# A change to a kernel

A Trainium2 kernel in raw Bass. Each change is traced through the code before it is run; then its result is given, and at the end why.

## The inputs

From the reference program:

~~~python
D_MODEL = 2048
BATCH = 1
SEQ = 512
DEPTH = 2
DEC_BATCH = 8
DEC_SEQ = 1
PAST_LEN = 512
PAGE_SIZE = 128
N_META = 16
NORM_EPS = 1e-6
POOL_WIDTH = D_MODEL // 2
POOL_WINDOWS = (2, 4, 8, 16)
POOL_GROUP = POOL_WIDTH // len(POOL_WINDOWS)
POOL_CTX = max(POOL_WINDOWS) - 1
ATTN_WIDTH = D_MODEL // 2
DA_HEADS = 8
DA_VDIM = ATTN_WIDTH // DA_HEADS
DA_QKDIM = DA_VDIM // 2
DA_SCALE = DA_QKDIM ** -0.5
ROT_DIM = DA_QKDIM // 4
ROPE_THETA = 500000.0
LAMBDA_INIT = 0.8 - 0.6 * math.exp(-0.3 * 0)
Q_BLOCK = 128
EVEN_SPLITS = [POOL_WIDTH, 2 * POOL_WIDTH, 2 * POOL_WIDTH + ATTN_WIDTH,
               2 * POOL_WIDTH + 2 * ATTN_WIDTH, 2 * POOL_WIDTH + 3 * ATTN_WIDTH]
EVEN_IN = 2 * POOL_WIDTH + 4 * ATTN_WIDTH
GLA_HEADS = 4
GLA_KW = D_MODEL // 2
GLA_VW = D_MODEL
GLA_KDIM = GLA_KW // GLA_HEADS
GLA_VDIM = GLA_VW // GLA_HEADS
GLA_RANK = 16
GLA_TAU = 16.0
GLA_CHUNK = 64
ODD_SPLITS = [GLA_KW, 2 * GLA_KW, 2 * GLA_KW + GLA_VW, 2 * GLA_KW + 2 * GLA_VW]
~~~

The reference program's inputs, by name, type and shape:

~~~text
x_prompt: float32 [1, 512, 2048]
x_sample: float32 [8, 1, 2048]
cache_k: float32 [40, 128, 8, 128]
cache_v: float32 [40, 128, 8, 128]
state_pool: float32 [8, 15, 1024]
state_gla: float32 [8, 4, 256, 512]
page_table: int32 [8, 4]
meta_tokens: float32 [16, 2048]
pre_norm_0: float32 [2048]
post_norm_0: float32 [2048]
w_in_0: float32 [2048, 6144]
pool_w_0: float32 [4, 256, 256]
pool_scale_0: float32 [1024]
lambda_q1_0: float32 [64]
lambda_k1_0: float32 [64]
lambda_q2_0: float32 [64]
lambda_k2_0: float32 [64]
subln_0: float32 [128]
w_out_0: float32 [2048, 2048]
pre_norm_1: float32 [2048]
post_norm_1: float32 [2048]
w_in_1: float32 [2048, 6160]
gla_wa2_1: float32 [16, 1024]
gla_ba_1: float32 [1024]
gla_norm_1: float32 [512]
w_out_1: float32 [2048, 2048]
~~~

## The kernel

This version passes the check below. Parts that the changes do not touch are left out, as marked.

~~~python
from contextlib import ExitStack
import numpy as np
import concourse.bass as bass
from concourse import mybir
F32 = mybir.dt.float32
F32R = mybir.dt.float32r
I32 = mybir.dt.int32
ALU = mybir.AluOpType
ACT = mybir.ActivationFunctionType
AX = mybir.AxisListType
P = 128
D = 2048
KT = D // P
HC = KT // 2
META, SEQ, NB = 16, 512, 8
TP = META + SEQ
T = TP + NB
TH = T // 2
TT = 4
TAIL = TP - TT * P
TB = T - TT * P
EPS = 1e-6
NH, PAIRS = 8, 4
PAGE, NPG = 128, 4
SCALE = 64 ** -0.5
LAM_INIT = 0.2
CTX = 15
GH, GK, GV, RANK, TAU = 4, 256, 512, 16, 16.0
# ... lines 29 to 36 left out
class Signal:
    def __init__(self, sem, phases, by=1):
        self.sem, self.by, self.start, self.names, start = sem, by, {}, {}, 0
        for phase, names, times in phases:
            self.start[phase], self.names[phase] = start, list(names)
            start += len(names) * times
        self.total = start * by
    def at(self, phase, name, i=0):
        names = self.names[phase]
        return self.sem, (i * len(names) + (self.start[phase] + names.index(name) + 1)) * self.by
    def before(self, phase, name, i=0):
        names = self.names[phase]
        return self.sem, (i * len(names) + (self.start[phase] + names.index(name))) * self.by
PAIR_TILES = ["qA", "kA", "qB", "kB", "vA", "gA", "vB", "gB", "u0", "u1", "p0", "p1"]
PAIR_PLAN = {
# ... lines 52 to 68 stand in the diff
HEAD_OPS = [x for s in range(24) for x in HEAD_PLAN.get(s, "").split()]
PAIR_JOBS = [x for x in PAIR_OPS if x not in [f"S{t}{h}" for t in range(5) for h in "AB"]]
HEAD_JOBS = [x for x in HEAD_OPS if x[0] != "B"]
JOBS = {"pair": PAIR_JOBS, "head": HEAD_JOBS}
# ... lines 73 to 79 stand in the diff
N_HEAD = N_LR + 1
N_OUT1 = N_HEAD + len(HEAD_TILES) * GH
N_END = N_OUT1 + KT
X_IN0, X_OUT0, X_IN1, X_OUT1 = 0, KT, 2 * KT, 3 * KT
def constants():
# ... lines 85 to 93 left out
    pos = np.concatenate([np.arange(TP), np.full(NB, 512)]).astype(np.float64)
# ... lines 95 to 114 left out
def build(nc, A, O, n_both, n_first, n_second):
    y_prompt, y_sample, k_prompt, v_prompt, pool_prompt, gla_prompt, k_sample, v_sample, pool_sample, gla_sample = O
    ctx = ExitStack()
    with ctx:
# ... lines 119 to 128 left out
        mix = sb("mix", [P, KT, T])
# ... lines 130 to 135 left out
        tz = sb("tz", [P, 2, TH])
        te = sb("te", [P, 2, TH])
# ... lines 138 to 168 left out
        full = Signal(s_full, [("pair", PAIR_JOBS, PAIRS), ("head", HEAD_JOBS, GH)])
# ... lines 170 to 173 left out
        def freed_back(phase, job, i):
            sig = free_a if job in BY_ACT[phase] else free_d
            names = sig.names[phase]
            return sig.sem, i * len(names) + (sig.start[phase] + names.index(job) + 1 - len(names))
        def bank_of(phase, job):
            return scratch[JOBS[phase].index(job) % 2]
        class Chain:
            def __init__(self, sem, eng):
                self.sem, self.eng, self.base, self.n, self.i, self.per = sem, eng, 0, 0, None, 0
            def enter(self, i, per):
                self.base += self.n
                self.n, self.i, self.per = 0, i, per
            def leave(self, times):
                assert self.n == self.per, (self.n, self.per)
                self.base += self.per * times
                self.n, self.i = 0, None
            def link(self, ins):
                self.mark(ins)
                self.eng.wait_ge(self.sem, self.value())
# ... lines 193 to 197 left out
        sig = lambda name, *phases, by=1: Signal(sem(name), phases, by)
        score_ready = sig("scores_ready", ("pair", SCORES, PAIRS))
        max_ready = sig("max_ready", ("pair", ATTN, PAIRS))
        exp_done = sig("exp_done", ("credit", "a", 1), ("pair", ATTN, PAIRS))
        pd_ready = sig("pd_ready", ("pair", ATTN, PAIRS))
# ... lines 203 to 209 stand in the diff
        s_qb = [sem("s_qb0"), sem("s_qb1")]
        s_kv = [sem("s_kv0"), sem("s_kv1")]
        s_prod, s_kred = sem("s_prod"), sem("s_kred")
# ... lines 213 to 222 left out
        dq_ready = sig("dq_ready", ("head", chunks, GH))
        dec_ready = sig("decays_ready", ("head", chunks, GH))
        fac_ready = sig("factors_ready", ("head", chunks, GH))
        ed_exp = sig("ed_exp", ("head", chunks[1:], GH))
        ed_ready = sig("ed_ready", ("head", chunks[1:], GH))
# ... lines 228 to 309 left out
        eps, one = stat[:, 0:1], stat[:, 1:2]
# ... lines 311 to 330 left out
        def _(sp):
# ... lines 332 to 338 left out
            sp.dma_start(both[:], A["both"]).then_inc(s_const, 16)
# ... lines 340 to 343 left out
            for name, r, n in (("pre_norm_0", PRE0, 16), ("post_norm_0", POST0, 16), ("pre_norm_1", PRE1, 16),
                               ("post_norm_1", POST1, 16), ("pool_scale_0", PSC, 8), ("gla_ba_1", BA, 8),
                               ("gla_norm_1", GN, 4), ("subln_0", SUBG, 1)):
                sp.dma_start(rows[r:r + n, :], A[name].rearrange("(k p) -> k p", p=P)).then_inc(s_const, 16)
            load(0, 0, w_in0, pair_col(0, 0))
            load(0, 1, w_in0, pair_col(0, 0))
            sp.dma_start(pool_sample[:, 0:CTX - 1, :], A["state_pool"][:, 1:CTX, :]).then_inc(s_store, 16)
            sp.wait_ge(s_xd, 10)
            sp.wait_ge(s_xa, 10)
            sp.dma_start(h_dram[0].rearrange("k p t -> p k t"), mix[:]).then_inc(s_hst, 16)
            sp.wait_ge(s_rstd, 1)
            sp.wait_ge(s_cols, 1)
            sp.dma_start(first[:], A["first"]).then_inc(s_c0, 16)
            sp.dma_start(pages[:], A["page_table"].rearrange("b (o n) -> o (b n)", o=1)).then_inc(s_c0, 16)
            for i, name in enumerate(("lambda_q1_0", "lambda_k1_0", "lambda_q2_0", "lambda_k2_0")):
                sp.dma_start(lam4[:, i, :], A[name].rearrange("(o n) -> o n", o=1).to_broadcast([P, 64])).then_inc(s_c0, 16)
# ... lines 360 to 382 left out
            sp.dma_start(lower[:], A["lower"]).then_inc(s_c1, 16)
# ... lines 384 to 412 left out
        def _(pool):
# ... lines 414 to 418 left out
            def accumulate(r, j, k):
# ... lines 420 to 422 left out
                else:
                    pool.wait_ge(s_acc, r * KT + k)
                    pool.tensor_tensor(acc_of[r][:], acc_of[r][:], sq_of[j], ALU.add).then_inc(s_acc, 1)
# ... lines 426 to 430 left out
            def pair(g):
                for s in range(24):
                    lo(24 * g + s + 2, (s + 2) % 4)
                    for b in range(2 * (s - 11), 2 * (s - 10)) if 11 <= s < 15 else ():
                        pool.wait_ge(s_kv[b % 2], 512 * g + 64 * (b // 2 + 1))
                        pool.wait_ge(s_qb[b % 2], 64 * g + 16 * (b // 2 + 1))
                        pool.tensor_tensor(kv[b % 2][:], kv[b % 2][:], qb[b % 2][:, None, :].to_broadcast([P, NPG, 2 * P]),
                                           ALU.mult).then_inc(s_prod, 1)
# ... lines 439 to 453 left out
            for k in range(KT):
                pool.wait_ge(s_yt, k + 1)
                pool.wait_ge(s_hld[k % 2], 16 * (k // 2 + 1))
                pool.tensor_tensor(mix[:, k, :], mix[:, k, :], hbuf[:, k % 2, :], ALU.add).then_inc(s_hn, 1)
# ... lines 458 to 469 left out
            for k in range(KT):
                pool.wait_ge(s_yt, KT + k + 1)
                pool.wait_ge(s_hld[k % 2], 16 * (KT // 2 + k // 2 + 1))
                pool.tensor_tensor(mix[:, k, :], mix[:, k, :], hbuf[:, k % 2, :], ALU.add).then_inc(s_hn, 1)
        @block.scalar
        def _(act):
            chain = Chain(s_a, act)
# ... lines 477 to 480 left out
            def square(r, j, k, src, ready=None):
                act.wait_ge(s_acc, r * KT + k - 1) if not (isinstance(k, int) and r * KT + k < 2) else None
                act.activation(sq_of[j] if src.shape[1] == T else (tz, te)[j][:], src, ACT.Square).then_inc(s_sq, 1)
            def finish_rms(r):
                act.wait_ge(s_ss, r + 1)
                chain.link(act.activation(rstd[:], score2[:, :, 0:TH], ACT.Ln, scale=1.0 / D, bias=eps))
                act.activation(rstd[:], rstd[:], ACT.Exp, scale=-0.5).then_inc(s_rstd, 1)
# ... lines 488 to 492 left out
            for i in range(1, 20, 2):
# ... lines 494 to 496 left out
                act.copy(mix[:, 4 * kq:4 * kq + 4, tt * P:tt * P + w],
# ... lines 498 to 501 left out
            for k in range(KT):
                act.activation(xhi[:, k, :], mix[:, k, :], ACT.Copy, scale=cols[:, PRE0 + k:PRE0 + k + 1]).then_inc(s_xhi, 1)
                square(0, k % 2, k, mix[:, k, :])
            finish_rms(0)
            split(0, 0, 0)
# ... lines 507 to 515 stand in the diff
                    h, x = 2 * g + hb, "AB"[hb]
                    act.wait_ge(*full.at("pair", "KT0" + x, g))
                    act.wait_ge(s_kout, 32 * g + (16 * hb + 1))
                    act.copy(ktok[:], bank_of("pair", "KT0" + x)[:].rearrange("p (t e) -> p t e", t=TT)).then_inc(s_fa, 1)
                    act.wait_ge(*full.at("pair", "KT1" + x, g))
# ... lines 521 to 528 left out
                def v_rows(hb):
                    h, x = 2 * g + hb, "AB"[hb]
                    act.wait_ge(s_vout[hb], 48 * g + 1)
                    act.wait_ge(*full.at("pair", "VT0" + x, g))
                    act.copy(vtok[hb][:, 0:TT, :], bank_of("pair", "VT0" + x)[:].rearrange("p (t e) -> p t e", t=TT)).then_inc(s_fa, 1)
                    act.wait_ge(*full.at("pair", "VT1" + x, g))
# ... lines 535 to 539 left out
                def exps(t, hb):
                    act.wait_ge(*max_ready.at("pair", f"{t}{'AB'[hb]}", g))
                    if t < TT:
                        n = (t + 1) * P
                        for m in range(2):
                            last = act.activation(prob[:, m, 0:n], score2[:, m, 0:n], ACT.Exp, bias=small[:, 2 + m:3 + m],
                                                  scale=SCALE, accum_out=small[:, 4 + m:5 + m])
                    else:
                        last = act.activation(probw[0:2 * TAIL, 0:TP], score[0:2 * TAIL, 0:TP], ACT.Exp,
                                              bias=small[0:2 * TAIL, 2:3], scale=SCALE, accum_out=small[0:2 * TAIL, 4:5])
# ... lines 550 to 553 left out
                def o_rstd(hb):
                    x, half = "AB"[hb], TP // 2
                    for a in range(2):
                        act.wait_ge(*full.at("pair", f"SS{a}{x}", g))
                        act.activation(pd[:, a * half:(a + 1) * half], bank_of("pair", f"SS{a}{x}")[:, 0:half], ACT.Ln,
                                       scale=1.0 / P, bias=eps).then_inc(s_fa, 1)
                    act.wait_ge(*free_a.at("pair", f"SS1{x}", g))
                    act.activation(pd[:, 0:TP], pd[:, 0:TP], ACT.Exp, scale=-0.5).then_inc(ro_ready.sem, 1)
                def fetch(cache, b, ready):
                    page = [act.value_load(pages[0:1, b * NPG + pg:b * NPG + pg + 1], min_val=0, max_val=PHYS - 1) for pg in range(NPG)]
                    src = [cache[bass.ds(p, 1), :, bass.ds(g * 256, 256)].rearrange("o p d -> p (o d)") for p in page]
                    act.wait_ge(*ready)
                    for pg in range(NPG):
                        act.dma_start(kv[b % 2][:, pg, :], src[pg]).then_inc(s_kv[b % 2], 16)
                def fetch_q(b):
                    act.dma_start(qb[b % 2][:], q_dram[bass.ds(g, 1), b, :].to_broadcast([P, 2 * P])).then_inc(s_qb[b % 2], 16)
                ck = A["cache_k"].rearrange("n p h e -> n p (h e)")
                cv = A["cache_v"].rearrange("n p h e -> n p (h e)")
                for s in range(24):
                    tile = (s + 2) // 2
                    split(n0 + tile, s % 2, tile % 2)
                    if s == 3:
                        act.wait_ge(*free_d.before("pair", BY_DVE["pair"][0], g))
# ... lines 577 to 614 stand in the diff
                        act.copy(utok[0:TB, :], bank_of("pair", "UT")[0:TB, 0:256]).then_inc(s_fa, 1)
                        act.wait_ge(*free_a.at("pair", "UT", g))
# ... lines 617 to 623 stand in the diff
                    if s == 23:
                        act.wait_ge(*full.at("pair", "SN", g))
                        act.activation(small2[:, 16:32], bank_of("pair", "SN")[:, 0:16], ACT.Ln, scale=1.0 / P, bias=eps).then_inc(s_fa, 1)
# ... lines 627 to 635 stand in the diff
                act.wait_ge(s_mix, phase + 1)
                act.wait_ge(s_tile, (N_OUT0 if phase == 0 else N_OUT1) + 2)
                for k in range(KT):
                    act.activation(xhi[:, k, :], mix[:, k, :], ACT.Copy).then_inc(s_xhi, 1)
# ... lines 640 to 661 left out
            for k in range(KT):
                act.wait_ge(s_hn, k + 1)
                act.dma_start(h_dram[1, k], mix[:, k, :]).then_inc(s_hst, 16)
                if k + 2 < KT:
                    fetch_h(0, k + 2)
                act.activation(xhi[:, k, :], mix[:, k, :], ACT.Copy, scale=cols[:, PRE1 + k:PRE1 + k + 1]).then_inc(s_xhi, 1)
# ... lines 668 to 672 left out
            def head(s):
                n0 = N_HEAD + 12 * s
                def decay_logs(j):
# ... lines 676 to 680 left out
                    act.activation(tef, tef, ACT.Ln, bias=one).then_inc(s_ga, 1)
                def decays(c):
# ... lines 683 to 685 left out
                    for j in range(2):
                        for i in range(4 if c < TT else 1):
                            m, ref = (SUB * (i + 1), 4 * c + i) if c < TT else (TAIL, 16)
                            act.activation(ek[:, j, KOFF[i]:KOFF[i] + m], gb[:, j, c0:c0 + m], ACT.Exp,
                                           scale=-1.0 / TAU, bias=refs[:, j, ref:ref + 1])
                        last = act.activation(el[:, j, 0:w], gb[:, j, c0:c0 + w], ACT.Exp, scale=-1.0 / TAU, bias=lastr[:, j, c:c + 1])
                    last.then_inc(dec_ready.sem, 1)
                def decay_start(c):
                    c0, w = c * P, P if c < TT else TAIL
                    act.activation(ed[:, :, 0:w], gb[:, :, c0:c0 + w], ACT.Exp, scale=1.0 / TAU).then_inc(ed_exp.sem, 1)
                def o_rows(c):
                    c0, w = c * P, P if c < TT else TAIL
                    act.wait_ge(*full.at("head", f"OC{c}", s))
                    act.copy(og[:, :, c0:c0 + w], bank_of("head", f"OC{c}")[:, 0:4 * w].rearrange("p (v t) -> p v t", v=4)).then_inc(s_fa, 1)
                def v_rows(j):
                    act.wait_ge(*full.at("head", f"VT0{j}", s))
                    act.copy(gv[:, 0:TT, j * P:(j + 1) * P], bank_of("head", f"VT0{j}")[:].rearrange("p (t e) -> p t e", t=TT)).then_inc(s_fa, 1)
                    act.wait_ge(*full.at("head", f"VT1{j}", s))
                    act.copy(gv[0:TB, TT, j * P:(j + 1) * P], bank_of("head", f"VT1{j}")[0:TB, 0:P]).then_inc(s_fa, 1)
                def fetch_s(b):
# ... lines 706 to 708 left out
                    act.dma_start(sst[i][:], A["state_gla"][b, bass.ds(s, 1)].rearrange("o (j p) v -> p (o j) v", p=P)).then_inc(s_st[i], 16)
# ... lines 710 to 720 left out
                for c in range(24):
# ... lines 722 to 725 left out
                    if c == 4:
                        act.wait_ge(s_refs, s + 1)
                        act.activation(elast[:], lastr[:], ACT.Exp)
                        act.activation(eg[:], gb[:, :, TP:T], ACT.Exp, scale=1.0 / TAU).then_inc(s_last, 1)
# ... lines 730 to 744 left out
                    if c == 16: decays(1)
                    if c in (17, 19, 21, 23):
                        for b in (c - 17, c - 16):
# ... lines 748 to 754 stand in the diff
                            decay_start(c - 16)
                        if c < 20:
                            decays(c - 15)
                    if c == 22:
                        act.wait_ge(*free_d.at("head", "SU41", s))
# ... lines 760 to 762 left out
                            last = act.activation((gq, gk)[v // 2][:, v % 2, 0:TP], og[:, v, 0:TP], ACT.Square)
                        last.then_inc(s_gsq, 1)
                act.wait_ge(*free_d.at("head", "SO", s))
# ... lines 766 to 772 stand in the diff
                    act.activation(r[:, lo_t:hi_t], bank_of("head", f"SS{a}")[:, 0:hi_t - lo_t], ACT.Ln, scale=1.0 / GV, bias=eps).then_inc(s_fa, 1)
                act.wait_ge(*free_a.at("head", "SS2", s))
                act.activation(r, r, ACT.Exp, scale=-0.5).then_inc(ro_ready.sem, 1)
            with act.Fori(0, GH) as s:
                chain.enter(s, HEAD_LINKS_ACT)
                head(s)
                chain.leave(GH)
            act.wait_ge(s_gout, 16 * GH + 1)
            act.wait_ge(s_sout[0], 64 * GH + 1)
            act.wait_ge(s_sout[1], 64 * GH + 1)
# ... lines 783 to 798 left out
        def _(pe):
# ... lines 800 to 803 left out
            def chunk(n, par, kc, x_level):
# ... lines 805 to 807 left out
                pe.wait_ge(s_x, x_level + HC * (kc + 1))
# ... lines 809 to 838 left out
            def pair(g):
# ... lines 840 to 850 left out
                def run(op):
# ... lines 852 to 929 left out
                    elif op == "ST":
                        pe.wait_ge(s_kred, 8 * g + 8)
# ... lines 932 to 947 left out
                    elif op[0] == "V":
                        if op == "V0":
                            pe.wait_ge(*free_d.at("pair", "SD", g))
# ... lines 951 to 1081 left out
        def _(dve):
            chain = Chain(s_vc, dve)
            link = chain.link
            def evac(n, par, dst, scale=None):
# ... lines 1086 to 1089 left out
                else:
                    dve.scalar_tensor_tensor(out=dst, in0=src, scalar=scale, in1=rstd[:], op0=ALU.mult, op1=ALU.mult).then_inc(s_evac, 1)
                dve.wait_ge(s_evac, n + 3)
            def lows(level, scale_col=None):
                for k in range(KT):
                    dve.wait_ge(s_xhi, level + k + 1)
                    if scale_col is None:
                        dve.tensor_tensor(xlo[:, k, :], mix[:, k, :], xhi[:, k, :].bitcast(F32), ALU.subtract).then_inc(s_x, 1)
# ... lines 1098 to 1105 left out
            for i in range(0, 20, 2):
# ... lines 1107 to 1109 left out
                dve.tensor_copy(mix[:, 4 * kq:4 * kq + 4, tt * P:tt * P + w],
# ... lines 1111 to 1118 left out
            dve.tensor_reduce(lam[:, 4:6], lam4[:, 0:3:2, :], AX.X, ALU.add).then_inc(s_lam, 1)
# ... lines 1120 to 1123 left out
            link(dve.tensor_scalar(lam[:, 1:2], lam[:, 0:1], LAM_INIT, -1.0, ALU.add, ALU.mult))
            dve.scalar_tensor_tensor(out=lam[:, 2:3], in0=tmap[:, 1:2], scalar=lam[:, 1:2], in1=tmap[:, 0:1], op0=ALU.mult, op1=ALU.add)
            dve.scalar_tensor_tensor(out=lam[:, 3:4], in0=smap[:, 1:2], scalar=lam[:, 1:2], in1=smap[:, 0:1], op0=ALU.mult, op1=ALU.add)
            link(dve.memset(lam[:, 0:1], 1.0))
            dve.wait_ge(s_rstd, 1)
            dve.wait_ge(s_hst, 16)
            def pair(g):
# ... lines 1131 to 1139 stand in the diff
                    link(dve.tensor_tensor(dst[:], tzf, cos, ALU.mult))
                def rope_end(op, x, dst):
                    for a in range(2):
                        c = slice(a * TH, (a + 1) * TH)
                        dve.wait_ge(*full.at("pair", f"{op}{a}{x}", g))
                        dve.tensor_tensor(te[:, a, :], bank_of("pair", f"{op}{a}{x}")[:, 0:TH], sin[:, c], ALU.mult).then_inc(s_fd, 1)
                        dve.wait_ge(*free_d.at("pair", f"{op}{a}{x}", g))
                        last = dve.tensor_tensor(dst[:, c], dst[:, c], te[:, a, :], ALU.add)
# ... lines 1148 to 1161 left out
                def combine(t, hb):
                    dve.wait_ge(*exp_done.at("pair", f"{t}{'AB'[hb]}", g))
                    if t < TT:
# ... lines 1165 to 1168 left out
                        dve.scalar_tensor_tensor(out=pd[:, 0:n], in0=prob[:, 1, 0:n], scalar=small[:, 9:10], in1=prob[:, 0, 0:n],
                                                 op0=ALU.mult, op1=ALU.add).then_inc(pd_ready.sem, 1)
# ... lines 1171 to 1175 left out
                def probs_out(t, hb):
                    x, buf = "AB"[hb], pdT[(5 * hb + t) % 2]
                    dve.wait_ge(*full.at("pair", f"PT{t}{x}", g))
# ... lines 1179 to 1184 left out
                def output(t, hb):
                    x, w = "AB"[hb], P if t < TT else TAIL
                    dve.wait_ge(*full.at("pair", f"O{t}{x}", g))
                    dve.tensor_copy(oT[:, t * P:t * P + w], bank_of("pair", f"O{t}{x}")[:, 0:w]).then_inc(s_fd, 1)
# ... lines 1189 to 1195 left out
                def key_sums(b):
                    dve.wait_ge(s_prod, 8 * g + b + 1)
                    dve.tensor_reduce(sall[:, :, 4 * b:4 * b + 4], kv[b % 2][:].rearrange("p k (m d) -> p k m d", d=64),
                                      AX.X, ALU.add).then_inc(s_kred, 1)
                def own_key_scores():
# ... lines 1201 to 1203 left out
                    dve.tensor_reduce(small2[0:TB, 0:4], tef[0:TB, 0:2 * P].rearrange("p (m d) -> p m d", d=64), AX.X, ALU.add).then_inc(s_snr, 1)
                def pooled_rows():
                    w = 2 << g
                    dve.wait_ge(*full.at("pair", "SG", g))
                    src = bank_of("pair", "SG")[:, 0:2 * NB * CTX].rearrange("p (b r) -> p b r", r=CTX)
                    dve.tensor_reduce(small[:, 16:32], src[:, :, CTX - (w - 1):CTX], AX.X, ALU.add).then_inc(s_fd, 1)
                def window_means():
                    w = 2 << g
                    dve.wait_ge(*full.at("pair", "UT", g))
                    for j in range(2):
                        u = ub[:, j, 0:META + TP]
                        src, x = u, 1
                        for step in range(g + 1):
                            dst = win[step % 2]
                            link(dve.tensor_tensor(dst[:, 16:], src[:, 16:], src[:, 16 - x:META + TP - x], ALU.add))
# ... lines 1219 to 1225 left out
                        us, t8 = ub[:, j, META + TP:META + T], small[:, 16 + 8 * j:24 + 8 * j]
                        link(dve.tensor_tensor(t8, t8, us, ALU.add))
                        last = dve.scalar_tensor_tensor(out=us, in0=t8, scalar=1.0 / w, in1=us, op0=ALU.mult, op1=ALU.subtract)
# ... lines 1229 to 1237 stand in the diff
                    link(dve.tensor_tensor(small2[0:32, 33:34], small2[0:32, 32:33], small2[0:32, 40:41], ALU.max))
                    dve.tensor_scalar(small2[0:32, 34:35], small2[0:32, 33:34], -SCALE, None, ALU.mult).then_inc(max_ready.sem, 1)
                    dve.wait_ge(*exp_done.at("pair", "s", g))
                    link(dve.tensor_tensor(small2[0:32, 37:38], small2[0:32, 35:36], small2[0:32, 36:37], ALU.add))
                    link(dve.reciprocal(small2[0:32, 37:38], small2[0:32, 37:38]))
                    link(dve.tensor_tensor(small2[0:32, 38:39], small2[0:32, 37:38], lam[0:32, 3:4], ALU.mult))
                    link(dve.tensor_tensor(small2[0:32, 39:40], small2[0:32, 38:39], small2[0:32, 36:37], ALU.mult))
                    dve.tensor_scalar(sprob[:], sprob[:], small2[0:32, 38:39], None, ALU.mult)
                    dve.tensor_scalar(enew[:], ssel[0:32, :], small2[0:32, 39:40], None, ALU.mult).then_inc(pd_ready.sem, 1)
                def sample_probs():
                    dve.wait_ge(*full.at("pair", "SD", g))
                    dve.tensor_copy(pds[:], bank_of("pair", "SD")[:, 0:80]).then_inc(s_fd, 1)
                    dve.wait_ge(*free_d.at("pair", "SD", g))
                    link(dve.tensor_tensor(os.rearrange("p (b h) -> p b h", h=2), pds[:, 64:80].rearrange("p (b h) -> p b h", h=2),
                                           vs[:].rearrange("p h b -> p b h"), ALU.mult))
                def sample_values(i):
                    c = slice(4 * i, 4 * i + 4)
                    dve.wait_ge(*full.at("pair", f"V{i}", g))
                    dve.tensor_tensor(os[:, c], os[:, c], bank_of("pair", f"V{i}")[:, c], ALU.add).then_inc(s_fd, 1)
                    dve.wait_ge(*free_d.at("pair", f"V{i}", g))
                def pooled_out(j):
                    k = 2 * g + j
                    for a in range(2):
                        dve.wait_ge(*full.at("pair", f"PO{j}{a}", g))
                        m = mix[:, k, a * TH:(a + 1) * TH]
                        dve.scalar_tensor_tensor(out=m, in0=bank_of("pair", f"PO{j}{a}")[:, 0:TH], scalar=cols[:, PSC + k:PSC + k + 1],
                                                 in1=m, op0=ALU.mult, op1=ALU.mult).then_inc(s_fd, 1)
                def sample_mix():
                    dve.wait_ge(*ro_ready.at("pair", "s", g))
                    link(dve.scalar_tensor_tensor(out=os, in0=os, scalar=cols[:, SUBG8:SUBG8 + 1], in1=small2[:, 16:32], op0=ALU.mult, op1=ALU.mult))
                    m = mix[:, HC + 2 * g:HC + 2 * g + 2, TP:T]
                    link(dve.tensor_tensor(m, m, os.rearrange("p (b h) -> p h b", h=2), ALU.mult))
                for s in range(24):
# ... lines 1271 to 1275 left out
                    if s == 9:
                        evac(n0 + 4, 0, tz[:])
                        link(dve.tensor_copy(vs[:, 0, :], tzf[:, TP:T]))
                    if s == 11:
                        dve.wait_ge(*full.at("pair", "VT1A", g))
                        evac(n0 + 5, 1, tz[:])
                    if s == 12: gate("gA", mix[:, HC + 2 * g, :])
                    if s == 13:
                        evac(n0 + 6, 0, tz[:])
                        link(dve.tensor_copy(vs[:, 1, :], tzf[:, TP:T]))
# ... lines 1286 to 1297 stand in the diff
                        evac(n0 + 10 + (s - 21) // 2, (s - 21) // 2, tz[:])
                    for hb, s0 in ((0, 8), (1, 16)):
                        t = s - s0
                        if 1 <= t <= 5: probs_out(t - 1, hb)
                        if 2 <= t <= 6: output(t - 2, hb)
                        if t == 3: tail_queries(hb)
                        if 0 <= t <= 4:
# ... lines 1305 to 1314 stand in the diff
                        pooled_out(0)
                    if s == 23:
                        sample_mix()
                        mix_head(1)
                        gate("p1", mix[:, 2 * g + 1, :])
                        pooled_out(1)
            for g in range(PAIRS):
                pair(g)
            dve.wait_ge(*free_d.at("pair", "PO11", PAIRS - 1))
            dve.sem_inc(s_mix, 1)
            lows(X_OUT0)
            def out_stage(r, n0, post):
                with dve.Fori(0, KT // 2) as i:
                    for par in range(2):
                        k = 2 * i + par
                        dst = tile_at(mix, k).rearrange("p (a t) -> p a t", a=2)
# ... lines 1331 to 1334 left out
            def add_residual(k):
                dve.tensor_tensor(mix[:, k, :], mix[:, k, :], rstdf, ALU.mult).then_inc(s_yt, 1)
            out_stage(1, N_OUT0, POST0)
            dve.wait_ge(s_rstd, 2)
            def lows_and_sum(k):
# ... lines 1340 to 1346 left out
                else:
                    dve.tensor_tensor(acc[:], acc[:], sq_of[k % 2], ALU.add).then_inc(s_acc, 1)
# ... lines 1349 to 1362 left out
            dve.wait_ge(s_hst, 16 + 16 * KT)
            def head(s):
                n0 = N_HEAD + 12 * s
# ... lines 1366 to 1374 stand in the diff
                        dve.wait_ge(*full.at("head", f"G{j}{a}", s))
                        dve.tensor_scalar(gb[:, j, a * TH:(a + 1) * TH], bank_of("head", f"G{j}{a}")[:, 0:TH],
                                          ba_col(s, j), None, ALU.add).then_inc(s_fd, 1)
# ... lines 1378 to 1381 left out
                def running_sums(j):
# ... lines 1383 to 1385 left out
                    for c in range(TT + 1):
                        w = P if c < TT else TAIL
                        x = gb[:, j, c * P:c * P + w]
                        last = dve.tensor_tensor_scan(x, ones[:, 0:w], x, 0.0, ALU.mult, ALU.add)
# ... lines 1390 to 1405 left out
                def factors(c):
                    c0, w = c * P, P if c < TT else TAIL
                    dve.wait_ge(*dec_ready.at("head", str(c), s))
                    dve.tensor_tensor(eq[:, :, 0:w], eq[:, :, 0:w], gq[:, :, c0:c0 + w], ALU.mult)
                    dve.tensor_tensor(el[:, :, 0:w], el[:, :, 0:w], gk[:, :, c0:c0 + w], ALU.mult)
                    for i in range(4 if c < TT else 1):
                        m = SUB * (i + 1) if c < TT else TAIL
                        x = ek[:, :, KOFF[i]:KOFF[i] + m]
                        last = dve.tensor_tensor(x, x, gk[:, :, c0:c0 + m], ALU.mult)
                    last.then_inc(fac_ready.sem, 1)
# ... lines 1416 to 1419 left out
                def masked(c):
                    w = P if c < TT else TAIL
                    src = bank_of("head", f"SK{c}")
                    dve.wait_ge(*full.at("head", f"SK{c}", s))
# ... lines 1424 to 1428 left out
                def update(c):
                    for j in range(2):
                        dve.wait_ge(*full.at("head", f"SU{c}{j}", s))
# ... lines 1432 to 1434 left out
                        else:
                            dve.scalar_tensor_tensor(out=state[:, j, :], in0=state[:, j, :], scalar=elast[:, j, c:c + 1], in1=src[:],
                                                     op0=ALU.mult, op1=ALU.add).then_inc(s_fd, 1)
                def new_state(b):
                    i = b % 2
                    dve.wait_ge(s_sdec, 8 * s + b + 1)
                    dve.wait_ge(s_vb[i], 64 * s + 16 * (b // 2 + 1))
                    for j in range(2):
                        last = dve.scalar_tensor_tensor(out=sst[i][:, j, :], in0=vb[i][:], scalar=gk[:, j, TP + b:TP + b + 1], in1=sst[i][:, j, :],
                                                        op0=ALU.mult, op1=ALU.add)
                    last.then_inc(s_snew, 1)
                for c in range(24):
                    tile, done_tile = c // 2, c % 2 == 1
                    kind = HEAD_TILES[tile]
                    if done_tile:
# ... lines 1450 to 1452 left out
                        else:
                            if kind in ("v1", "v2", "v3"):
                                dve.wait_ge(*full.at("head", f"VT1{int(kind[1]) - 1}", s))
                            if kind == "g0":
                                dve.wait_ge(*full.at("head", "VT13", s))
                            evac(n0 + tile, par, tz[:])
# ... lines 1459 to 1466 left out
                    if c == 16:
                        factors(0)
                        link(dve.tensor_copy(qd[:, :, 0:NB * NB:NB + 1], gq[:, :, TP:T]))
                        new_state(0)
                        new_state(1)
# ... lines 1472 to 1478 stand in the diff
                            dve.wait_ge(s_last, s + 1)
                            dve.wait_ge(s_gout, 16 * s + 1)
                        update(k)
                        if k < 4:
                            query_decay(k + 1)
# ... lines 1484 to 1493 stand in the diff
                        dve.wait_ge(*full.at("head", "SO", s))
                        dve.wait_ge(*free_a.at("head", "OC4", s))
                        dve.tensor_copy(og[:, :, TP:T], bank_of("head", "SO")[:, 0:4 * NB].rearrange("p (v b) -> p v b", v=4)).then_inc(s_fd, 1)
                gate(3)
                dve.wait_ge(*ro_ready.at("head", "o", s))
                r = ek[:].rearrange("p j t -> p (j t)")[:, 0:T]
                for v in range(4):
                    link(dve.scalar_tensor_tensor(out=og[:, v, :], in0=og[:, v, :], scalar=cols[:, GN + v:GN + v + 1], in1=r, op0=ALU.mult, op1=ALU.mult))
                    m = tile_at(mix, 4 * s + v)
# ... lines 1503 to 1507 left out
            with dve.Fori(0, GH) as s:
                chain.enter(s, HEAD_LINKS)
                head(s)
                chain.leave(GH)
# ... lines 1512 to 1544 left out
~~~

## The check

Each version is built for the chip and then run in the instruction-level simulator with its race detector on. The run must end, and the outputs must be finite and agree with the reference within bounds. A version can fail by a data race, a semaphore race, a deadlock, NaN or inf, wrong values, a read of memory that it has not written, or a refusal by the build. The simulator fills memory that was never written with NaN and refuses most reads of bytes that still belong to an earlier tile.

## Change 1, to the kernel above

~~~diff
--- before.py
+++ after.py
@@ -52,17 +52,17 @@
     2: "RQ0A RQ1A", 4: "RK0A RK1A", 5: "KT0A KT1A", 6: "RQ0B RQ1B",
     8: "RK0B RK1B S0A", 9: "KT0B KT1B PT0A S1A", 10: "VT0A VT1A PT1A O0A S2A", 11: "PT2A O1A S3A",
     12: "PT3A O2A S4A", 13: "PT4A O3A", 14: "O4A VT0B VT1B", 15: "ST SS0A SS1A",
-    16: "SG SD S0B", 17: "PT0B S1B V0", 18: "PT1B O0B S2B V1", 19: "PT2B O1B S3B V2",
-    20: "PT3B O2B S4B V3 UT", 21: "PT4B O3B", 22: "O4B PO00 PO01",
+    16: "S0B SG", 17: "PT0B S1B SD", 18: "PT1B O0B S2B V0", 19: "PT2B O1B S3B V1",
+    20: "PT3B O2B S4B V2 UT", 21: "PT4B O3B V3", 22: "O4B PO00 PO01",
     23: "SN SS0B SS1B PO10 PO11",
 }
-HEAD_LINKS = 22
-HEAD_LINKS_ACT = 4
+HEAD_LINKS = 14
+PAIR_LINKS_ACT, HEAD_LINKS_ACT = 8, 12
 HEAD_TILES = ["v0", "v1", "v2", "v3", "q0", "q1", "k0", "k1", "g0", "g1", "g2", "g3"]
 HEAD_PLAN = {
     1: "G00 G01", 2: "G10 G11 VT00 VT10", 4: "VT01 VT11", 6: "VT02 VT12", 8: "VT03 VT13",
-    16: "SK0 B0 B1", 17: "OC0 SU00 SU01 SK1", 18: "OC1 SU10 SU11 SK2 B2 B3",
-    19: "OC2 SU20 SU21 SK3", 20: "OC3 SU30 SU31 SK4 B4 B5", 21: "OC4 SU40 SU41",
+    16: "SK0 B0 B1", 17: "OC0 SU00 SU01 SK1", 18: "OC1 SU10 SU11 B2 B3 SK2",
+    19: "OC2 SU20 SU21 SK3", 20: "OC3 SU30 SU31 B4 B5 SK4", 21: "OC4 SU40 SU41",
     22: "B6 B7", 23: "SO SS0 SS1 SS2",
 }
 PAIR_OPS = [x for s in range(24) for x in PAIR_PLAN.get(s, "").split()]
@@ -73,7 +73,7 @@
 BY_ACT = {"pair": [j for j in PAIR_JOBS if j[:2] in ("KT", "VT", "SS", "UT", "SN")],
           "head": [j for j in HEAD_JOBS if j[:2] in ("VT", "OC", "SS")]}
 BY_DVE = {p: [j for j in JOBS[p] if j not in BY_ACT[p]] for p in JOBS}
-ATTN = [f"{t}A" for t in range(5)] + ["s"] + [f"{t}B" for t in range(5)]
+ATTN = [f"{t}A" for t in range(5)] + ["0B", "s"] + [f"{t}B" for t in range(1, 5)]
 SCORES = [x for x in ATTN if x != "s"]
 N_OUT0 = len(PAIR_TILES) * PAIRS
 N_LR = N_OUT0 + KT
@@ -203,7 +203,7 @@
         rope_ready = sig("rope_ready", ("pair", ["qA", "kA", "qB", "kB"], PAIRS))
         osq_ready = sig("osq_ready", ("pair", ["A", "s", "B"], PAIRS))
         ro_ready = sig("ro_ready", ("pair", ["A", "s", "B"], PAIRS), ("head", ["o"], GH))
-        gexp_ready = sig("gexp_ready", ("pair", ["gA", "gB", "p0", "p1"], PAIRS), ("head", ["g0", "g1", "g2", "g3"], GH))
+        sigmoid_ready = sig("sigmoid_ready", ("pair", ["gA", "gB", "p0", "p1"], PAIRS), ("head", ["g0", "g1", "g2", "g3"], GH))
         s_qk, s_kout = sem("s_qk"), sem("s_kout")
         s_vout = [sem("s_vout0"), sem("s_vout1")]
         s_sg, s_pw, s_uout = sem("s_sg"), sem("s_pw"), sem("s_uout")
@@ -507,9 +507,11 @@
             split(0, 1, 0)
             act.wait_ge(s_lam, 1)
             act.activation(lam[:, 6:8], lam[:, 4:6], ACT.Exp).then_inc(s_lam, 1)
-            def gate_exp(phase, name, n, i):
+            def sigmoid(phase, name, n, i):
                 act.wait_ge(s_evac, n + 3)
-                act.activation(te[:], tz[:], ACT.Exp, scale=-1.0).then_inc(gexp_ready.sem, 1)
+                chain.link(act.activation(te[:], tz[:], ACT.Exp, scale=-1.0))
+                chain.link(act.activation(te[:], te[:], ACT.Ln, bias=one))
+                act.activation(te[:], te[:], ACT.Exp, scale=-1.0).then_inc(sigmoid_ready.sem, 1)
             def pair(g):
                 n0 = 12 * g
                 def k_rows(hb):
@@ -577,38 +579,38 @@
                         act.dma_start(spool[:], A["state_pool"][:, :, bass.ds(g * 256, 256)].rearrange("b r c -> (b r) c")).then_inc(s_sg, 16)
                         act.dma_start(pw[:], A["pool_w_0"][bass.ds(g, 1)].rearrange("o (c p) d -> p (o c) d", p=P)).then_inc(s_pw, 16)
                     if s == 5: k_rows(0)
+                    if s == 15:
+                        fetch(cv, 0, (s_kred, 8 * g + 7))
+                        fetch(cv, 1, (s_kred, 8 * g + 8))
                     if s == 8:
                         used = free_d.before("pair", BY_DVE["pair"][0], g)
                         fetch(ck, 0, used)
                         fetch(ck, 1, used)
                     if s == 9: k_rows(1)
                     if s == 10: v_rows(0)
-                    if s == 12: gate_exp("pair", "gA", n0 + 5, g)
+                    if s == 12: sigmoid("pair", "gA", n0 + 5, g)
+                    for b in range(2 * (s - 11), 2 * (s - 10)) if 12 <= s < 15 else ():
+                        act.wait_ge(s_prod, 8 * g + b - 1)
+                        fetch_q(b)
+                        fetch(ck, b, (s_kred, 8 * g + b - 1))
                     if s == 14:
                         v_rows(1)
                         o_square(0)
                     if s == 15: o_rstd(0)
-                    if s == 16: gate_exp("pair", "gB", n0 + 7, g)
+                    if s == 16: sigmoid("pair", "gB", n0 + 7, g)
                     if 8 <= s < 13: exps(s - 8, 0)
                     if 16 <= s < 21: exps(s - 16, 1)
                     if s == 10:
                         act.wait_ge(s_qk, 96 * g + 97)
                         fetch_q(0)
                         fetch_q(1)
-                    for b in range(2 * (s - 10), 2 * (s - 9)) if 11 <= s < 14 else ():
-                        act.wait_ge(s_prod, 8 * g + b - 1)
-                        fetch_q(b)
-                        fetch(ck, b, (s_kred, 8 * g + b - 1))
-                    if s == 14:
-                        fetch(cv, 0, (s_kred, 8 * g + 7))
-                        fetch(cv, 1, (s_kred, 8 * g + 8))
-                    if s == 15:
+                    if s == 16:
                         act.wait_ge(*max_ready.at("pair", "s", g))
                         act.activation(sprob[:], sprob[:], ACT.Exp, bias=small2[0:32, 34:35], scale=SCALE, accum_out=small2[0:32, 35:36])
                         act.activation(small2[0:32, 36:37], small2[0:32, 40:41], ACT.Exp, bias=small2[0:32, 34:35], scale=SCALE).then_inc(exp_done.sem, 1)
-                    if 17 <= s < 20:
-                        for b in (2 * (s - 16), 2 * (s - 16) + 1):
-                            fetch(cv, b, full.at("pair", f"V{s - 17}", g))
+                    if 18 <= s < 21:
+                        for b in (2 * (s - 17), 2 * (s - 17) + 1):
+                            fetch(cv, b, full.at("pair", f"V{s - 18}", g))
                     if s == 21:
                         act.wait_ge(*full.at("pair", "UT", g))
                         act.wait_ge(s_uout, 32 * g + 1)
@@ -617,7 +619,7 @@
                         act.dma_start(pool_prompt[0, :, bass.ds(g * 256, 256)], utok[1:TAIL, :]).then_inc(s_uout, 16)
                         act.dma_start(pool_sample[:, CTX - 1, bass.ds(g * 256, 256)], utok[TAIL:TB, :]).then_inc(s_uout, 16)
                     if s == 22:
-                        gate_exp("pair", "p0", n0 + 10, g)
+                        sigmoid("pair", "p0", n0 + 10, g)
                         act.wait_ge(*free_d.at("pair", "V3", g))
                         act.activation(small2[:, 0:16], small[:, 32:48], ACT.Square).then_inc(osq_ready.sem, 1)
                         o_square(1)
@@ -627,9 +629,11 @@
                         act.wait_ge(*free_a.at("pair", "SN", g))
                         act.activation(small2[:, 16:32], small2[:, 16:32], ACT.Exp, scale=-0.5).then_inc(ro_ready.sem, 1)
                         o_rstd(1)
-                gate_exp("pair", "p1", n0 + 11, g)
+                sigmoid("pair", "p1", n0 + 11, g)
             with act.Fori(0, PAIRS) as g:
+                chain.enter(g, PAIR_LINKS_ACT)
                 pair(g)
+                chain.leave(PAIRS)
             for s_out, n in ((s_kout, 32), (s_qk, 96), (s_vout[0], 48), (s_vout[1], 48), (s_uout, 32)):
                 act.wait_ge(s_out, n * PAIRS + 1)
             def mix_hi(phase):
@@ -748,7 +752,7 @@
                             store_s(b)
                         for b in (c - 15, c - 14) if c < 23 else ():
                             fetch_s(b)
-                    if c in (18, 20, 22): gate_exp("head", f"g{(c - 18) // 2}", n0 + 8 + (c - 18) // 2, s)
+                    if c in (18, 20, 22): sigmoid("head", f"g{(c - 18) // 2}", n0 + 8 + (c - 18) // 2, s)
                     if 17 <= c < 22:
                         o_rows(c - 17)
                         if c < 21:
@@ -766,7 +770,7 @@
                 for v in range(4):
                     last = act.activation((gq, gk)[v // 2][:, v % 2, TP:T], og[:, v, TP:T], ACT.Square)
                 last.then_inc(s_gsq, 1)
-                gate_exp("head", "g3", n0 + 11, s)
+                sigmoid("head", "g3", n0 + 11, s)
                 r = ek[:].rearrange("p j t -> p (j t)")[:, 0:T]
                 for a, (lo_t, hi_t) in enumerate(SS_COLS):
                     act.wait_ge(*full.at("head", f"SS{a}", s))
@@ -1131,9 +1135,7 @@
                 n0 = 12 * g
                 os = small[:, 32:48]
                 def gate(name, dst):
-                    dve.wait_ge(*gexp_ready.at("pair", name, g))
-                    link(dve.tensor_scalar(te[:], te[:], 1.0, None, ALU.add))
-                    link(dve.reciprocal(te[:], te[:]))
+                    dve.wait_ge(*sigmoid_ready.at("pair", name, g))
                     link(dve.tensor_tensor(dst, tzf, tef, ALU.mult))
                 def rope_start(n, dst):
                     evac(n, n % 2, tz[:])
@@ -1229,9 +1231,10 @@
                         if j == 0:
                             link(last)
                     last.then_inc(s_d, 1)
-                def sample_softmax():
+                def sample_scores():
                     dve.wait_ge(*full.at("pair", "ST", g))
                     dve.tensor_copy(sprob[:], bank_of("pair", "ST")[0:4 * NB, :]).then_inc(s_fd, 1)
+                def sample_softmax():
                     dve.wait_ge(*free_d.at("pair", "ST", g))
                     link(dve.tensor_reduce(small2[0:32, 32:33], sprob[:], AX.X, ALU.max))
                     dve.wait_ge(s_sn, g * 16 + 16)
@@ -1286,12 +1289,13 @@
                     if s == 15:
                         dve.wait_ge(*full.at("pair", "VT1B", g))
                         evac(n0 + 7, 1, tz[:])
-                        sample_softmax()
+                        key_sums(6)
+                        key_sums(7)
+                        sample_scores()
                         mix_head(0)
-                    if s == 16:
-                        pooled_rows()
-                        sample_probs()
-                        gate("gB", mix[:, HC + 2 * g + 1, :])
+                    if 12 <= s < 15:
+                        key_sums(2 * (s - 12))
+                        key_sums(2 * (s - 12) + 1)
                     if s in (17, 19):
                         evac(n0 + 8 + (s - 17) // 2, (s - 17) // 2, ub[:, (s - 17) // 2, META:].rearrange("p (a t) -> p a t", a=2))
                     if s in (21, 23):
@@ -1305,10 +1309,12 @@
                             maxima(t, hb)
                             combine(t, hb)
                     if s == 10: own_key_scores()
-                    if 11 <= s < 15:
-                        key_sums(2 * (s - 11))
-                        key_sums(2 * (s - 11) + 1)
-                    if 17 <= s < 21: sample_values(s - 17)
+                    if s == 16:
+                        pooled_rows()
+                        sample_softmax()
+                        gate("gB", mix[:, HC + 2 * g + 1, :])
+                    if s == 17: sample_probs()
+                    if 18 <= s < 22: sample_values(s - 18)
                     if s == 21: window_means()
                     if s == 22:
                         gate("p0", mix[:, 2 * g, :])
@@ -1366,9 +1372,7 @@
                 def two(buf, j):
                     return buf[:, j, :].rearrange("p (a t) -> p a t", a=2)
                 def gate(v):
-                    dve.wait_ge(*gexp_ready.at("head", f"g{v}", s))
-                    link(dve.tensor_scalar(te[:], te[:], 1.0, None, ALU.add))
-                    link(dve.reciprocal(te[:], te[:]))
+                    dve.wait_ge(*sigmoid_ready.at("head", f"g{v}", s))
                     link(dve.tensor_tensor(tile_at(mix, 4 * s + v), tzf, tef, ALU.mult))
                 def decay_logits(j):
                     for a in range(2):
@@ -1472,7 +1476,9 @@
                         masked(0)
                         distances(1)
                         factors(1)
-                    if c in (18, 20, 22): gate((c - 18) // 2)
+                    if c in (18, 20, 22):
+                        new_state(c - 16)
+                        new_state(c - 15)
                     if 17 <= c < 22:
                         k = c - 17
                         if k == 0:
@@ -1484,10 +1490,8 @@
                             masked(k + 1)
                         if k < 3:
                             distances(k + 2)
-                            factors(k + 2)
-                    if c in (18, 20, 22):
-                        new_state(c - 16)
-                        new_state(c - 15)
+                    if 17 <= c < 20: factors(c - 15)
+                    if c in (18, 20, 22): gate((c - 18) // 2)
                     if c == 23:
                         dve.wait_ge(s_so, 8 * s + 8)
                         dve.tensor_copy(srow, score[0:NB, 0:GV]).then_inc(s_srow, 1)
~~~

### Trace

1. Hunks in diff order.
   - PAIR_PLAN moves S0B before SG, and SD, V0..V3 one step later.
   - HEAD_LINKS goes 22→14, HEAD_LINKS_ACT 4→12, and PAIR_LINKS_ACT = 8 is new.
   - HEAD_PLAN puts B2 B3 before SK2 and B4 B5 before SK4.
   - ATTN becomes 0A..4A, 0B, s, 1B..4B.
   - `gexp_ready` is renamed `sigmoid_ready`.
   - `sigmoid` on ACT does Exp, Ln, Exp in place in `te`.
   - The ACT fetches of cv and ck move one step later, as does the sample exp.
   - ACT's pair loop enters and leaves the chain.
   - DVE gates lose two links each. `sample_softmax` is split. key_sums, SG, SD and V handling move.
   - In the head, new_state moves forward and gate moves back.

2. Sigmoid arithmetic. 1/(1+e^-x) equals exp(-ln(1+e^-x)). The Ln uses `bias=one`, a [P,1] operand that the head's decay_logs already uses the same way; its memset is left out. Each in-place step waits through `chain.link`, so the read-after-write on `te` is covered. The last Exp increments `sigmoid_ready`, and `gate` waits on it before reading `tef`.

3. Chain counts, since `leave` asserts them. A DVE head gate drops two links and there are four gates: 22-8=14. ACT's head gains 4·2=8: 4+8=12. ACT's pair has gA, gB, p0 and p1: 8. Pair code had no `enter` before, and the printed pair code on ACT has no other link; some lines are left out. The link in finish_rms(0) is folded in by `base += n`, and `leave` adds 8·4. DVE's pair is unrolled in Python and needs no constant.

4. Does each ATTN signal fire in list order? DVE at s=16 runs maxima(0,1) and combine(0,1) in the hb loop, then pooled_rows and sample_softmax: max_ready order 0B, s. ACT at s=16 runs sigmoid gB, exps(0,1), then the sample exp: exp_done order 0B, s. pd_ready has combine(0B), then the `enew` write. All three match "0B","s", and 1B follows at s=17.

5. Does s_fd rise in BY_DVE order? From ST to PO01 the list is ST, SG, PT0B, SD, PT1B, O0B, V0, PT2B, O1B, V1, PT3B, O2B, V2, PT4B, O3B, V3, O4B, PO00, PO01. DVE does:
   - s=15: ST in sample_scores.
   - s=16: SG.
   - s=17: probs_out PT0B, then sample_probs SD.
   - s=18: PT1B, O0B, then sample_values(0).
   - s=21: PT4B, O3B, V3.
   - s=22: O4B, PO00, PO01.
   The two orders agree entry by entry.

6. Key pipeline with g=0.
   - Pool at s=11 makes products 0,1 from the fetches at ACT s=8 and the queries at s=10.
   - DVE at s=12 runs gate gA (ACT sigmoid at s=12 comes before its fetches), then key_sums(0),(1), before the hb loop.
   - ACT at s=12 fetches b=2 on s_prod≥1 and s_kred≥1, and b=3 on 2 and 2. exps(4,0) follows, and DVE's maxima(4) come after its key_sums, so nothing loops back.
   - Pool at s=12 multiplies 2,3. DVE at s=13 sums them after evac of tile 6, whose chunk 13 uses lo(13), issued by Pool at s=11 ahead of any blocked product.
   - ACT at s=13 fetches 4,5 on s_kred 3,4.
   - The last trip is ACT s=14 for 6,7 (s_kred 5,6), Pool s=14, DVE s=15.
   lo(15) is issued in Pool s=13 after products 2,3, which is early enough for chunk 15.

7. Suspicion: DVE now runs key_sums(6),(7) after `evac(n0 + 7, 1, tz[:])`, while PE's ST at s=15 waits `s_kred, 8 * g + 8`. If PE ran its s=15 operations before chunk 15, tile 7 would never finish and all would stop. PE's loop order is left out, but banks decide much. ST, SS0A and SS1A are consecutive jobs, so by `% 2` SS1A shares ST's bank. In the earlier, passing version ST's copy out was also behind evac of tile 7 at s=15. SS1A could then be issued only after that evac, so chunk 15 must precede SS1A in that order. With operations run as a group after their chunk, ST sits behind chunk 15 too, and the cycle is absent. An order that splits the group around a chunk would not be excluded by this.

8. The cv side. ACT at s=15 fetches cv 0 and 1 on s_kred 7 and 8, given by key_sums on DVE, which wait on nothing later from ACT. Then o_rstd(0) waits on SS0A, and mix_head(0) on DVE waits on it after ST is freed; no loop. At s=18, exps(2,1) precede the wait for V0. PE's V0 needs SD freed (DVE s=17) and PT1B's bank freed (DVE s=18 probs_out). cv 2,3 then serve V1 at PE 19, and s=20 loads 6,7 for V3 at 21. Each refill of a kv half waits for the full of its reader.

9. Banks at the shifted jobs: SD follows SG's bank (freed DVE 16), O0B follows SD (17), V1 follows PT2B (19), O3B follows UT (ACT 21), V3 follows PT4B (21), PO00 follows V3 (21). Each releaser can run without the waiting job.

10. The sprob split: the copy increments s_fd, and sample_softmax begins with `free_d.at("pair", "ST", g)`, which closes that read. ACT's exp of sprob waits max_ready "s". `tz` and `te` for gB are held from evac at s=15 to the gate at s=16. The next printed evac into tz is at s=21, while s=17 and s=19 go to `ub`. The bodies of maxima and mix_head are partly left out, but the same pattern spans gA from s=11 to 12.

11. Head: at c=18 DVE runs new_state(2),(3) first, which feed B2 B3; only then does masked(2) need SK2, now after B3 on PE. ACT fetched states 2,3 at c=17. SK2's factors(2) ran at c=17. gate(0) still precedes the evac of g1 at c=19. "B" jobs are outside HEAD_JOBS, so banks do not shift.

12. Weighing: no fault was found. The riskiest place is ST waiting on sums now behind tile 7's evac; the shared ST/SS1A bank in `bank_of` answers it. The riskiest new access is the in-place `te`, closed by `chain.link`. The forecast is that the version should pass, with hidden PE order and hidden waits as the remainder.

Verdict before the run: it passes the check (chance of passing: 84 in 100).

### Result

The version passed the check.

## Why change 1 passed

A near version deadlocked:

~~~text
DeadlockException: Deadlock detected!
simulate(): machine quiescent with 6 timeline(s) still parked — deadlock:
  Core 0: DVE waits for ACT, ACT waits for DVE.
  The program has branches, so an instruction said to be still to come may never run.
  Core 0: DVE is stuck at I-8473 (TensorTensor, kernel.py:1139): sigmoid_ready (Sem150) is 0 and must be >= 1. ACT I-1986 (Activation, kernel.py:514) would add 1, but comes 36 instructions after I-10791, where ACT is stuck; 7 more instructions would add to it.
[cut]
~~~

From that version to this one (the hunks that bear on the fault; 4 others are left out):

~~~diff
--- before.py
+++ after.py
@@ -580,8 +580,4 @@
                         act.dma_start(pw[:], A["pool_w_0"][bass.ds(g, 1)].rearrange("o (c p) d -> p (o c) d", p=P)).then_inc(s_pw, 16)
                     if s == 5: k_rows(0)
-                    for b in range(2 * (s - 11), 2 * (s - 10)) if 12 <= s < 15 else ():
-                        act.wait_ge(s_prod, 8 * g + b - 1)
-                        fetch_q(b)
-                        fetch(ck, b, (s_kred, 8 * g + b - 1))
                     if s == 15:
                         fetch(cv, 0, (s_kred, 8 * g + 7))
@@ -594,4 +590,8 @@
                     if s == 10: v_rows(0)
                     if s == 12: sigmoid("pair", "gA", n0 + 5, g)
+                    for b in range(2 * (s - 11), 2 * (s - 10)) if 12 <= s < 15 else ():
+                        act.wait_ge(s_prod, 8 * g + b - 1)
+                        fetch_q(b)
+                        fetch(ck, b, (s_kred, 8 * g + b - 1))
                     if s == 14:
                         v_rows(1)
~~~

The tightest place is stage 12. On DVE, `if s == 12: gate("gA", mix[:, HC + 2 * g, :])` stands before `key_sums(2 * (s - 12))`, and the gate waits on `sigmoid_ready`. On ACT, the fetch of b = 2 waits on `(s_kred, 8 * g + b - 1)`, which is 1 for g = 0. Only `key_sums(0)` brings `s_kred` to 1. ACT therefore has to issue sigmoid gA before that fetch. This version does: `if s == 12: sigmoid("pair", "gA", n0 + 5, g)` comes first, then the b loop.

The near version had the b loop above the sigmoid. Its message shows DVE at the gate's TensorTensor with `sigmoid_ready` at 0, needing 1. The ACT Activation that would add 1 comes 36 instructions after the one where ACT is stuck. What ACT awaited is cut from the message; `s_kred` ≥ 1 at b = 2 is the likely wait, since `s_prod` ≥ 1 needs only Pool's product of pages already fetched. The printed orders close the cycle by themselves. In the kernel before the change, DVE ran `key_sums(0)` and `key_sums(1)` at s = 11, ahead of gA's gate at s = 12, and ACT's first b loop also ran at s = 11.

The deciding rule comes from the code and the message: two in-order engines may not both wait for something that the other issues only after its own blocked wait.

On a chip. No chip run of this version is shown, and a pass in the simulator leaves that open.

The trace in hindsight. Step 6 decided it: "ACT sigmoid at s=12 comes before its fetches", with the recounted waits 1 and 2, then 3 and 4, then 5 and 6. Step 8 has one false phrase: "Each refill of a kv half waits for the full of its reader". cv 0 and 1 wait on `s_kred` 7 and 8, as that step itself says earlier; only cv 2 to 7 wait on the full of V0 to V2. The other counts hold: 14, 12 and 8 links, and the bank pairs. Step 7 rested on PE's left-out loop order, and steps 10 and 11 on partly hidden bodies; the pass settles the ST doubt for this schedule. Step 12 named ST as riskiest, while the near version shows the gA and key_sums order to be the tight spot.

To carry over. When cross-engine fetches and sums are moved to a stage that also holds a gate, write out both engines' order within that stage and check that, of two signals that the engines await from each other, at least one is issued before its own engine's wait on the other.
